# Hybrid layer: local attention, bidirectional gated recurrence and feed-forward block

A Trainium2 kernel in Tile, and a series of changes to it. Each change is traced through the code, then its result is given.

The kernel normalises the input, projects it to attention, recurrent and gate channels, and spills these, the recurrent ones after their scan, to DRAM tiles; later stages read them back for attention, mixing and the feed-forward part. Most float32 products are made from float32r halves: `split` writes a hi and a lo half, and `mm3_steps` issues three matmuls per 128-row block. `Stream` walks the list `specs`: `load_to` fetches raw weights into three "wraw" slots, `split_to` writes pairs, all but one, into three "w" slots, and `next(ls)` returns entry `self.i` and then splits `ls` entries ahead. Under `tc.manual_schedule()` each engine gets its instructions in the order written, and a slot passes to a new tile only after the readers of the old one. The generator `gates` spends 24 steps on each of its 16 weights, three chunks of eight, and the code interleaves these steps with the last recurrent block and with attention.

## The inputs

The reference program's inputs, by name, type and shape:

~~~text
x_prompt: float32 [1, 1024, 1024]
x_sample: float32 [1, 512, 1024]
norm_mix_pre: float32 [1, 1024]
w_in: float32 [1, 1024, 6144]
attn_sink: float32 [1, 8]
conv_w: float32 [1, 4, 1280]
conv_b: float32 [1, 1280]
lru_w_a: float32 [1, 2, 10, 128, 128]
lru_b_a: float32 [1, 2, 1280]
lru_w_i: float32 [1, 2, 10, 128, 128]
lru_b_i: float32 [1, 2, 1280]
lru_lambda: float32 [1, 2, 1280]
w_attn_proj: float32 [1, 1024, 1024]
w_rec_proj: float32 [1, 1280, 1024]
w_out: float32 [1, 1024, 1024]
norm_mix_post: float32 [1, 1024]
norm_ffn_pre: float32 [1, 1024]
w_ffn_in: float32 [1, 1024, 5632]
w_ffn_out: float32 [1, 2816, 1024]
norm_ffn_post: float32 [1, 1024]
~~~

## The kernel

This version passes the check below. Parts that the changes do not touch are left out, as marked.

~~~python
from contextlib import ExitStack
import numpy as np
import concourse.bass as bass
import concourse.tile as tile
from concourse import mybir
from concourse._compat import with_exitstack
F32 = mybir.dt.float32
F32R = mybir.dt.float32r
I32 = mybir.dt.int32
AF = mybir.ActivationFunctionType
ALU = mybir.AluOpType
PSUM = bass.MemoryType.PSUM
DRAM = bass.MemoryType.DRAM
D = 1024
KD = 8
T = 1536
CH = 512
SEQS = ((0, 1024), (1024, 512))
NB = 12
HD = 128
NQ = 8
NKV = 2
GRP = 4
NL = 10
FF = 2816
KF = 22
EPS = 1e-6
SCALE = 1.0 / float(np.sqrt(128.0))
NEG = -1e30
BLK_SEQ = [(0, 8)] * 8 + [(8, 12)] * 4
O_CONVW, O_CONVB, O_BA, O_BI, O_LAM = 0, 40, 50, 70, 90
O_NPRE, O_NPOST, O_NFFN, O_NFPOST, O_SINK = 110, 118, 126, 134, 142
NPAR = 150
# ... lines 34 to 36 left out
class Buf:
    def __init__(self, t, bank=False):
        self.t, self.bank = t, bank
        self.w, self.r = (0.0, None), (0.0, None)
        self.stage, self.free, self.ok = None, True, False
        self.home, self.stale = None, False
    def last(self):
        return max(self.w[0], self.r[0])
class Op:
    def __init__(self, eng, n, fn, reads, writes):
        self.eng, self.n, self.fn, self.reads, self.writes = eng, n, fn, reads, writes
        self.two = len(reads) > 1 and not any(b.bank for b in reads)
class Ring:
    def __init__(self, bufs):
        self.bufs = list(bufs)
        for b in self.bufs:
            b.home = self
    def take(self):
        while not self.bufs:
            yield lambda: self.bufs
        self.bufs.sort(key=Buf.last)
        return self.bufs.pop(0)
    def put(self, b):
        assert b not in self.bufs
        self.bufs.append(b)
class Slot(Buf):
    def __init__(self, pool, tag, shape, types):
        self.pool, self.tag, self.shape, self.types, self.n = pool, tag, shape, types, 0
        super().__init__(self.tile(0))
        self.fo = False
    def tile(self, i):
        self.n += 1
        return self.pool.tile(self.shape, self.types[i], name=f"{self.tag}_{self.n}", tag=self.tag)
    def fresh(self):
        if self.stale:
            self.t, self.stale = self.tile(0), False
    def halves(self):
        yield lambda: self.free
        t, self.free, self.stale = self.tile(1), False, True
        self.parts = [Buf(t[:, j, :]) for j in range(2)]
        for b in self.parts:
            b.w, b.r, b.home = self.w, self.r, self
        return list(self.parts)
    def put(self, b):
        self.parts.remove(b)
        self.w, self.r = max(self.w, b.w, key=lambda x: x[0]), max(self.r, b.r, key=lambda x: x[0])
        self.free = not self.parts
def give(b):
    b.home.put(b)
def get(queue):
    while not queue:
        yield lambda: queue
    return queue.pop(0)
class Sched:
    RATE = {"E": (0.0, 2258.0), "V": (0.155, 960.0), "P": (0.23, 420.0), "A": (0.18, 1200.0)}
    def __init__(self, engines):
        self.engines, self.t = engines, dict.fromkeys(engines, 0.0)
        self.wire, self.programs, self.steps = 0.0, [], 0
    def spawn(self, gen, rank):
        self.programs.append([gen, rank, None])
    def head(self, p):
        while True:
            h = p[2]
            if isinstance(h, Op):
                return h
            if h is not None and not h():
                return None
            self.steps += 1
            try:
                p[2] = next(p[0])
            except StopIteration:
                self.programs.remove(p)
                return None
    def start(self, op, eng):
        def seen(x):
            return x[0] if x[1] == eng else x[0] + 0.1
        return max([self.t[eng]] + [seen(b.w) for b in op.reads]
                   + [max(seen(b.w), seen(b.r)) for b in op.writes])
    def end(self, op, eng, at):
        d = self.RATE[eng][0] + op.n / self.RATE[eng][1]
        if eng == "V" and op.two and "P" in self.t:
            d += min(max(self.t["P"] - at, 0.0), 2 * d) / 2
        return at + d
    def place(self, op):
        if op.eng != "VP":
            return self.start(op, op.eng), op.eng
        v, p = self.start(op, "V"), self.start(op, "P")
        return (p, "P") if self.end(op, "P", p) < self.end(op, "V", v) else (v, "V")
    def run(self):
        while self.programs:
            best, steps = None, self.steps
            for p in list(self.programs):
                op = self.head(p)
                if op is not None:
                    at, eng = self.place(op)
                    if best is None or (at, p[1]) < best[:2]:
                        best = (at, p[1], eng, p, op)
            if best is None:
                if self.programs and steps == self.steps:
                    raise RuntimeError("nothing can be issued")
                continue
            at, _, eng, p, op = best
            op.fn(self.engines[eng])
            if eng == "S":
                self.t["S"] = at + 0.4
                self.wire = max(self.wire, at + 1.3) + op.n * 512 / 300e3
                end = self.wire + 0.7
            else:
                end = self.t[eng] = self.end(op, eng, at)
            for b in op.reads:
                b.r = max(b.r, (end, eng), key=lambda x: x[0])
            for b in op.writes:
                b.w = (end, eng)
            p[2] = None
@with_exitstack
def layer(ctx, tc, xT, par, w_z, w_v, w_g, w_pa, w_prA, w_prB, w_o, w_fi, w_foA, w_foB, rope, cst, yT):
    nc = tc.nc
    pe, act, dve, pool, sp = nc.tensor, nc.scalar, nc.vector, nc.gpsimd, nc.sync
    ctx.enter_context(tc.manual_schedule())
    def f32(ap):
        return ap.bitcast(F32)
    dram = ctx.enter_context(tc.tile_pool(name="dram", bufs=1, space=DRAM))
    qsp = [dram.tile([128, T], F32, name=f"qsp{h}", tag=f"qsp{h}") for h in range(NQ)]
    ksp = [dram.tile([128, T], F32, name=f"ksp{h}", tag=f"ksp{h}") for h in range(NKV)]
    vsp = dram.tile([128, NB, 256], F32, name="vsp", tag="vsp")
    rsp = [dram.tile([128, T], F32, name=f"rsp{h}", tag=f"rsp{h}") for h in range(NL)]
    gsp = [dram.tile([128, T], F32, name=f"gsp{h}", tag=f"gsp{h}") for h in range(16)]
    asp = [[dram.tile([128, GRP, CH], F32, name=f"asp{h}_{c}", tag=f"asp{h}_{c}") for c in range(3)]
           for h in range(NKV)]
    const = ctx.enter_context(tc.tile_pool(name="const", bufs=1))
    P_ = const.tile([128, NPAR], F32, name="par")
    ones = const.tile([128, 128], F32, name="ones")
    dve.memset(ones, 1.0)
    lru = const.tile([128, 4, 20], F32, name="lru")
    negc, halfc = lru[:, 0, :], lru[:, 1, :]
    eps_t = const.tile([128, 1], F32, name="eps_t")
    dve.memset(eps_t, EPS)
    def rstd_from(ps, out, t, evac=None):
        act.activation(out, ps, AF.Abs_reciprocal_sqrt, bias=eps_t, scale=1.0 / D)
        if evac:
            act.activation(evac[0], evac[1], AF.Copy, scale=evac[2])
        dve.scalar_tensor_tensor(out=t, in0=ps, scalar=D * EPS, in1=out, op0=ALU.add, op1=ALU.mult)
        dve.scalar_tensor_tensor(out=t, in0=t, scalar=-0.5 / D, in1=out, op0=ALU.mult, op1=ALU.mult)
        dve.scalar_tensor_tensor(out=out, in0=t, scalar=1.5, in1=out, op0=ALU.add, op1=ALU.mult)
    def softplus_const(pl):
        def t(nm):
            return pl.tile([128, 20], F32, name=nm, bufs=1)
        ay, kf, f, e, w, w2, p, r = (t(x) for x in ("ay", "kf", "fr", "ee", "ww", "w2", "pp", "rr"))
        ki = pl.tile([128, 20], I32, name="ki", bufs=1)
        lam = P_[:, O_LAM:O_LAM + 20]
        dve.tensor_scalar(out=ay, in0=lam, scalar1=-1.0, scalar2=None, op0=ALU.mult)
        dve.tensor_tensor(out=ay, in0=ay, in1=lam, op=ALU.max)
        dve.tensor_scalar(out=ay, in0=ay, scalar1=87.0, scalar2=None, op0=ALU.min)
        dve.tensor_scalar(out=kf, in0=ay, scalar1=LOG2E, scalar2=None, op0=ALU.mult)
# ... lines 191 to 218 left out
        dve.tensor_tensor(out=p, in0=p, in1=w, op=ALU.add)
        dve.tensor_scalar(out=r, in0=lam, scalar1=-1.0, scalar2=0.0, op0=ALU.mult, op1=ALU.max)
        dve.scalar_tensor_tensor(out=r, in0=p, scalar=2.0, in1=r, op0=ALU.mult, op1=ALU.add)
        dve.tensor_scalar(out=negc, in0=r, scalar1=-8.0, scalar2=None, op0=ALU.mult)
        dve.tensor_scalar(out=halfc, in0=r, scalar1=4.0, scalar2=None, op0=ALU.mult)
    wp = ctx.enter_context(tc.tile_pool(name="wp", bufs=1))
    sides = {}
    def wpair(nm):
        t = wp.tile([128, 2, 1024], F32R, name=nm, tag="w", bufs=3)
        return t[:, 0, :], t[:, 1, :]
    def split(x, hi, lo, eng):
        act.activation(hi, x, AF.Copy)
        eng.tensor_tensor(out=lo, in0=x, in1=f32(hi), op=ALU.subtract)
    class Stream:
        def __init__(self, specs):
            self.specs, self.raws, self.hls = specs, {}, {}
            self.nl = self.ns = self.i = 0
        def load_to(self, j):
            while self.nl < min(j, len(self.specs)):
                src = self.specs[self.nl][0]
                n = src.shape[1]
                r = wp.tile([128, 1024], F32, name=f"wr{self.nl}", tag="wraw", bufs=3)
# ... lines 241 to 243 left out
        def split_to(self, j):
            while self.ns < min(j, len(self.specs)):
                self.load_to(self.ns + 1)
                _, alloc, eng = self.specs[self.ns]
                x = self.raws.pop(self.ns)
                n = x.shape[1]
                hi, lo = alloc(f"w{self.ns}")
                split(x, hi[:, :n], lo[:, :n], eng)
                self.hls[self.ns] = (hi, lo)
                self.ns += 1
        def next(self, ls=2):
            self.split_to(self.i + 1)
            w = self.hls.pop(self.i)
            self.i += 1
            self.ahead(ls)
            return w
        def ahead(self, ls=2):
            self.split_to(self.i + ls)
            self.load_to(self.ns + 3)
    def mm3(ps, ws, rhs, start=True, stop=True):
        for _ in mm3_steps(ps, ws, rhs, start, stop):
            pass
    def mm3_steps(ps, ws, rhs, start=True, stop=True):
        n = len(ws)
        for k, (wh, wl) in enumerate(ws):
            xh, xl = rhs[k]
            pe.matmul(ps, wh, xh, start=start and k == 0, stop=False)
            pe.matmul(ps, wh, xl, start=False, stop=False)
            pe.matmul(ps, wl, xh, start=False, stop=stop and k == n - 1)
            yield
    def wk(w, nk=8, m=128):
        return [(w[0][:, k * m:(k + 1) * m], w[1][:, k * m:(k + 1) * m]) for k in range(nk)]
    ZK, ZQ, ZRX, ZRG, ZGA = 0, 2, 10, 20, 30
    cpools = {}
    def bpair(nm):
        t = b0.tile([128, 2, 1024], F32R, name=nm, tag="bw", bufs=1)
        return t[:, 0, :], t[:, 1, :]
    specs = [(w_v[j], wpair, pool) for j in range(2)] + [(w_z[ZK], wpair, pool), (w_z[ZK + 1], bpair, pool)]
    specs += [(w_z[ZQ + j], wpair, pool) for j in range(NQ)]
    for n in range(NL):
        specs += [(w, wpair, pool) for w in [w_z[ZRX + n]] + [w_g[i] for i in range(n - 1, n) if n] + [w_z[ZRG + n]]]
    specs += [(w_z[ZGA], wpair, pool), (w_g[NL - 1], wpair, pool)]
    specs += [(w_z[ZGA + j], wpair, pool) for j in range(1, 16)]
    specs += [(w_prB[0][:, :1024], wpair, pool), (w_prB[0][:, 1024:], wpair, pool)]
    ws = Stream(specs)
    top = ctx.enter_context(tc.tile_pool(name="top", bufs=1, side="right"))
    top.tile([128, 104], F32, name="top")
    hp_cm = tc.tile_pool(name="hp", bufs=1, side="right")
    hp = hp_cm.__enter__()
    cs = hp.tile([128, 512], F32, name="cst")
    ident = cs[:, 0:128]
    mask = cs[:, 128:512]
    X1 = [hp.tile([128, 2, CH], F32, name=f"x1_{k}", tag=f"h{k}_2") for k in range(0, KD, 2)]
    H = [[hp.tile([128, 2, CH], F32R, name=f"h{k}_{c}", tag=f"h{k}_{c}") for k in range(KD)] for c in range(2)]
    def hs(c, lo=0, hi=CH):
        return [(H[c][k][:, 0, lo:hi], H[c][k][:, 1, lo:hi]) for k in range(KD)]
    b0_cm = tc.tile_pool(name="b0", bufs=2, reuse_waits="tile")
    b0 = b0_cm.__enter__()
    ps0_cm = tc.tile_pool(name="ps0", bufs=7, space=PSUM)
    ps0 = ps0_cm.__enter__()
    xs, xp = {}, {}
    def load_x(c, k0, k1, t0=0, t1=CH):
        for k in range(k0, k1, 2):
            if (c, k) not in xp:
                xp[c, k] = X1[k // 2] if c == 1 else b0.tile([128, 2, CH], F32, name=f"x{c}_{k}", tag="x", bufs=4)
                xs[c, k], xs[c, k + 1] = xp[c, k][:, 0, :], xp[c, k][:, 1, :]
            sp.dma_start(xp[c, k][:, :, t0:t1],
                         xT[k * 128:(k + 2) * 128, c * CH + t0:c * CH + t1].rearrange("(a p) t -> p a t", p=128))
    load_x(0, 0, KD, 0, 256)
    ws.load_to(2)
    sp.dma_start(P_, par)
    load_x(0, 0, KD, 256, CH)
    ws.load_to(4)
    load_x(1, 0, KD)
    rope_t = b0.tile([32, 2, 1024], F32, name="rope_t", bufs=1)
    sp.dma_start(rope_t, rope)
    sp.dma_start(cs, cst)
    def sq_tile(c, k):
        return b0.tile([128, CH], F32, name=f"sq{c}_{k}", tag="sq", bufs=3)
    def stats_steps(c, t0=0, t1=CH):
        acc = b0.tile([128, CH], F32, name=f"acc{c}_{t0}", tag="acc")[:, t0:t1]
        sq = None
        for k in range(KD + 1):
            if k > 1:
                dve.tensor_tensor(out=acc, in0=acc, in1=sq, op=ALU.add)
            if k < KD:
                sq = sq_tile(c, k)[:, t0:t1] if k else acc
                act.activation(sq, xs[c, k][:, t0:t1], AF.Square)
            yield acc
    def stats_in(c):
        *_, acc = stats_steps(c)
        return acc
    def st_tile(c):
        return ps0.tile([128, CH], F32, name=f"pst{c}", tag="st", bufs=1)
    def rstd_of(c, ps, n):
        rstd = b0.tile([128, CH], F32, name=f"rstd{c}", tag="rstd")[:, :n]
        rstd_from(ps[:, :n], rstd, b0.tile([128, CH], F32, name=f"nt{c}", tag="nt", bufs=1)[:, :n])
        return rstd
    def rstd_in(c, acc, n=CH):
        ps = st_tile(c)
        pe.matmul(ps[:, :n], ones, acc, start=True, stop=True)
        return rstd_of(c, ps, n)
    def norm_steps(c, rstd, t0=0, t1=CH, engs=(pool, dve, pool)):
        for k in range(KD + 1):
            if k < KD:
                hf = b0.tile([128, CH], F32, name=f"hf{c}_{k}", tag="hf", bufs=3)[:, :t1 - t0]
# ... lines 350 to 356 left out
    def norm_in(*a, **kw):
        for _ in norm_steps(*a, **kw):
            pass
    def rope_copy(ps, n=CH):
        st = b0.tile([128, CH], F32, name="qst", tag="qst", bufs=6)[:, :n]
        act.activation(st, ps[:, :n], AF.Copy)
        return st
    def rope_store(st, dst, t0, n=CH):
        sw = b0.tile([32, CH], F32, name="qsw", tag="qsw", bufs=1)[:, :n]
# ... lines 366 to 369 left out
        dve.tensor_tensor(out=st[0:32, :], in0=st[0:32, :], in1=sw, op=ALU.add)
        pool.dma_start(dst[:, t0:t0 + n], st)
    def v_blocks(*bs):
        xr = []
# ... lines 374 to 376 left out
        ps = [ps0.tile([128, 256], F32, name=f"psv{b}", tag="z") for b in bs]
# ... lines 378 to 380 left out
        for p, b in zip(ps, bs):
            st = b0.tile([128, 256], F32, name="vst", tag="vst", bufs=3)
            act.activation(st, p, AF.Copy)
            act.dma_start(vsp[:, b, :], st)
    def k_evac(ps, t0, n):
        st = [rope_copy(ps[j], n) for j in range(2)]
        yield
        for j in range(2):
            rope_store(st[j], ksp[j], t0, n)
        yield
    def k_parts(t0, n):
        ps = [ps0.tile([128, CH], F32, name=f"psk{j}_{t0}", tag="z") for j in range(2)]
        c, o = t0 // CH, t0 % CH
        yield from zip(*(mm3_steps(ps[j][:, :n], wk(wkq[j]), hs(c, o, o + n)) for j in range(2)), strict=True)
        yield k_evac(ps, t0, n)
    *_, acc = stats_steps(0, 0, 256)
    rstd = rstd_in("0a", acc, 256)
    wvt = [ws.next(0) for _ in range(2)]
    wkq = []
    for k, (_, acc) in enumerate(zip(norm_steps(0, rstd, 0, 256, (dve, dve)), stats_steps(0, 256, CH), strict=True)):
        if k in (2, 4):
            wkq.append(ws.next(0))
    st1 = stats_steps(1)
    for _ in range(4):
        next(st1)
    v_blocks(0, 1)
    for k, evac in enumerate(k_parts(0, 256)):
# ... lines 408 to 415 left out
    for k, evac in enumerate(k_parts(256, 256)):
        if k == 2:
            rstd = rstd_in(1, acc)
            for i, _ in enumerate(norm_steps(1, rstd)):
                if i % 2 and i > 2:
                    next(st2)
    evac1 = evac
    for _, evac in zip(range(KD + 1), k_parts(CH, CH), strict=True):
        pass
    *_, acc = st2
    next(evac0)
    next(evac1)
    H.append([hp.tile([128, 2, CH], F32R, name=f"h{k}_2", tag=f"h{k}_2") for k in range(KD)])
    v_blocks(4, 5)
    rstd = rstd_in(2, acc)
    next(evac)
    norm_in(2, rstd)
    next(evac0)
    next(evac1)
    list(evac)
    v_blocks(6, 7)
    v_blocks(8, 9, 10, 11)
    ws.ahead(2)
    for evac in k_parts(2 * CH, CH):
        pass
    list(evac)
    softplus_const(b0)
    for dst in qsp:
        w = ws.next()
        for c in range(3):
            ps = ps0.tile([128, CH], F32, name=f"psq{c}", tag="z")
# ... lines 447 to 450 left out
    la_cm = tc.tile_pool(name="la", bufs=1, reuse_waits="tile")
    la = la_cm.__enter__()
    psA_cm = tc.tile_pool(name="psA", bufs=8, space=PSUM, reuse_waits="tile")
    psA = psA_cm.__enter__()
    rx = la.tile([128, 2048], F32, name="rx")
    pool.memset(rx[:, 0:2], 0.0)
    pool.memset(rx[:, 1026:1028], 0.0)
    pool.memset(rx[:, 1540:1541], 0.0)
    RXC = (2, 514, 1028)
    RXS = ((0, 0, 1024), (1026, 1024, 512))
    def products(nm, n, w):
        for c in range(3):
            ps = psA.tile([128, CH], F32, name=f"{nm}{n}_{c}", tag="z")
            mm3(ps, wk(w), hs(c))
            yield c, ps
    def conv(n):
        xc = la.tile([128, T], F32, name=f"xc{n}", tag="xc")
        xh = la.tile([128, T], F32R, name=f"xh{n}", tag="xh")
        xl = la.tile([128, T], F32R, name=f"xl{n}", tag="xl")
# ... lines 470 to 481 left out
    def chain_gates(n, w, xc, xh, xl):
        R, I = {}, {}
        for d in range(2):
            for j, (nm, dic, off) in enumerate((("r", R, O_BA), ("i", I, O_BI)), 2 * d):
                dic[d] = la.tile([128, T], F32, name=f"{nm}{n}_{d}", tag=f"{nm}{d}")
                for c in range(3):
                    ps = psA.tile([128, CH], F32, name=f"pg{n}_{j}_{c}", tag="z")
                    mm3(ps, [(w[0][:, j * 128:(j + 1) * 128], w[1][:, j * 128:(j + 1) * 128])],
                        [(xh[:, c * CH:(c + 1) * CH], xl[:, c * CH:(c + 1) * CH])])
                    act.activation(dic[d][:, c * CH:(c + 1) * CH], ps, AF.Sigmoid,
                                   bias=P_[:, off + d * NL + n:off + d * NL + n + 1])
            dve.tensor_tensor(out=I[d], in0=I[d], in1=xc, op=ALU.mult)
        return R, I
    def chain_coeffs(n, R, I):
        S = {}
        for d in range(2):
            S[d] = la.tile([128, T], F32, name=f"s{n}_{d}", tag=f"s{d}")
            act.activation(S[d], R[d], AF.Tanh, scale=halfc[:, d * NL + n:d * NL + n + 1])
        for d in range(2):
            act.activation(R[d], R[d], AF.Exp, scale=negc[:, d * NL + n:d * NL + n + 1])
        for d in range(2):
            act.activation(S[d], S[d], AF.Sqrt)
        return S
    def chain_scan(n, R, I, S):
        for d in range(2):
            dve.tensor_tensor(out=I[d], in0=I[d], in1=S[d], op=ALU.mult)
            dve.scalar_tensor_tensor(out=I[d], in0=R[d], scalar=1.0, in1=I[d], op0=ALU.add, op1=ALU.mult)
        for d in range(2):
            for s0, sl in SEQS:
                o, a, u = (x[:, s0:s0 + sl] for x in (S[d], R[d], I[d]))
                if d == 1:
                    o, a, u = o[:, ::-1], a[:, ::-1], u[:, ::-1]
                dve.tensor_tensor_scan(out=o, data0=a, data1=u, initial=0.0, op0=ALU.mult, op1=ALU.add)
    def chain_out(n, S, gel, eng=pool):
        eng.tensor_tensor(out=S[0], in0=S[0], in1=S[1], op=ALU.add)
        eng.tensor_tensor(out=gel, in0=S[0], in1=gel, op=ALU.mult)
        pool.dma_start(rsp[n], gel)
    xs_n, gels = None, {}
    for n in range(NL):
        for c, ps in list(products("prx", n, ws.next())):
            act.activation(rx[:, RXC[c]:RXC[c] + CH], ps, AF.Copy)
        if n:
            R, I = chain_gates(n - 1, ws.next(), *xs_n)
            S = chain_coeffs(n - 1, R, I)
        prg = list(products("prg", n, ws.next()))
        xs_n = conv(n)
        gels[n] = la.tile([128, T], F32, name=f"gel{n}", tag="gel", bufs=3)
        for c, ps in prg:
            act.activation(gels[n][:, c * CH:(c + 1) * CH], ps, AF.Gelu_apprx_tanh)
        if n:
            chain_scan(n - 1, R, I, S)
            chain_out(n - 1, S, gels.pop(n - 1))
    def gates():
        for j in range(16):
            w = ws.next()
            for c in range(3):
                ps = cpools["zps"](f"pgt{j}_{c}")
                for _ in mm3_steps(ps, wk(w), hs(c)):
                    yield
                st = cpools["zst"](f"gst{j}_{c}")
                act.activation(st, ps, AF.Copy)
                pool.dma_start(gsp[j][:, c * CH:(c + 1) * CH], st)
    ga = gates()
    cpools["zps"] = lambda nm: psA.tile([128, CH], F32, name=nm, tag="z")
    cpools["zst"] = lambda nm: la.tile([128, CH], F32, name=nm, tag="gel", bufs=3)
    ZA = 50
    for i in range(24):
        next(ga)
    R, I = chain_gates(NL - 1, ws.next(), *xs_n)
    S = chain_coeffs(NL - 1, R, I)
    for i in range(24, 48):
        next(ga)
    chain_scan(NL - 1, R, I, S)
    for i in range(48, ZA):
        next(ga)
    chain_out(NL - 1, S, gels.pop(NL - 1), dve)
    psA_cm.__exit__(None, None, None)
    la_cm.__exit__(None, None, None)
    b1_cm = tc.tile_pool(name="b1", bufs=2, reuse_waits="tile")
    b1 = b1_cm.__enter__()
    ps1_cm = tc.tile_pool(name="ps1", bufs=1, space=PSUM, reuse_waits="tile")
    ps1 = ps1_cm.__enter__()
    psz_cm = tc.tile_pool(name="psz", bufs=3, space=PSUM, reuse_waits="tile")
    psz = psz_cm.__enter__()
    CHB = [(0, 5), (3, 8), (8, 12)]
    GROUPS = [(kv, c) for c in range(3) for kv in range(2)]
    LD_AT = ((1, "s", 1), (1, "p", 1), (2, "t", 1), (2, "s", 2), (3, "p", 0), (3, "p", 2), (0, "t", 1))
    def att_load(kv, c):
        b_lo, b_hi = CHB[c]
        nb = b_hi - b_lo
        def load(nm, src):
            r = b1.tile([128, 640], F32, name=f"{nm}{kv}{c}", tag="braw", bufs=2)
            n = src.shape[1] * (src.shape[2] if len(src.shape) > 2 else 1)
            sp.dma_start(r[:, :n] if len(src.shape) == 2 else r[:, :n].rearrange("p (b d) -> p b d", d=128), src)
            return r[:, :n]
        def qsrc(g):
            return qsp[kv * GRP + g][:, c * CH:(c + 1) * CH]
        def q_split(g):
            qh = b1.tile([128, 2, CH], F32R, name=f"qh{kv}{c}{g}", tag="qh", bufs=6)
            split(qr[g], qh[:, 0, :], qh[:, 1, :], dve)
            qs.append(qh)
# ... lines 583 to 586 left out
        vh = b1.tile([128, 2, 640], F32R, name=f"vh{kv}{c}", tag="vh", bufs=2)
# ... lines 588 to 596 left out
        kh = b1.tile([128, 2, 640], F32R, name=f"kh{kv}{c}", tag="kh", bufs=1)
# ... lines 598 to 604 left out
    def att_scores(kv, c, b, d, out):
        s0, s1 = BLK_SEQ[b]
        w0, w1 = max(b - 1, s0), min(b + 2, s1)
        n = (w1 - w0) * 128
        mo = (w0 - (b - 1)) * 128
        sm = b1.tile([128, 4, 8], F32, name=f"sm{kv}{b}", tag="sm", bufs=4)[:, :, :GRP]
        Ps = []
        for g in range(GRP):
            ps = ps1.tile([128, 384], F32, name=f"pss{kv}{b}{g}", tag="s", bufs=2)
# ... lines 614 to 618 left out
            p = b1.tile([128, 384], F32, name=f"p{kv}{b}{g}", tag="p", bufs=5)
            dve.tensor_tensor_reduce(out=p[:, :n], in0=ps[:, :n], in1=mask[:, mo:mo + n], scale=SCALE,
                                     scalar=P_[:, O_SINK + kv * GRP + g:O_SINK + kv * GRP + g + 1],
                                     op0=ALU.add, op1=ALU.max, accum_out=sm[:, 0, g:g + 1])
            dve.tensor_scalar(out=sm[:, 0, g:g + 1], in0=sm[:, 0, g:g + 1], scalar1=-1.0, scalar2=None, op0=ALU.mult)
            act.activation(p[:, :n], p[:, :n], AF.Exp, bias=sm[:, 0, g:g + 1], accum_out=sm[:, 1, g:g + 1])
# ... lines 625 to 634 left out
    def att_trans(kv, c, b, w0, w1, Ps, d, out):
        pts = []
        for j in range(w1 - w0):
            pt = ps1.tile([128, 512], F32, name=f"pt{kv}{b}{j}", tag="t", bufs=2)
            for g in range(GRP):
                pe.transpose(pt[:, g * 128:(g + 1) * 128], Ps[g][:, j * 128:(j + 1) * 128], ident)
            p2 = b1.tile([128, 2, 512], F32R, name=f"p2{kv}{b}{j}", tag="p2", bufs=3)
# ... lines 642 to 646 left out
    def att_pv(kv, c, b, w0, w1, pts, d):
        ps = ps1.tile([128, 512], F32, name=f"po{kv}{b}", tag="o", bufs=1)
# ... lines 649 to 653 left out
        st = b1.tile([128, GRP, 128], F32, name=f"ast{kv}{b}", tag="ast", bufs=2)
        act.activation(st, ps.rearrange("p (g q) -> p g q", q=128), AF.Copy)
        pool.dma_start(asp[kv][c][:, :, (b - 4 * c) * 128:(b - 4 * c + 1) * 128], st)
    def attention():
        d = None
        ld = att_load(*GROUPS[0])
        for _ in range(7):
            d = next(ld)
            yield
        s1 = None
        for i, (kv, c) in enumerate(GROUPS):
            for b in range(4 * c, 4 * c + 4):
                def steps(gen, kind, b=b - 4 * c):
                    nonlocal ld, d
                    for x, _ in enumerate(gen):
                        if (b, kind, x) == (1, "s", 1) and i + 1 < len(GROUPS):
                            ld = att_load(*GROUPS[i + 1])
                        if (b, kind, x) in LD_AT and ld:
                            d = next(ld) or d
                        yield
                o1, o2 = [], []
                if s1 is not None:
                    yield from steps(att_trans(*s1, o2), "t")
                if b == 4 * c:
                    for x in ld:
                        d = x or d
                    ld = None
                yield from steps(att_scores(kv, c, b, d, o1), "s")
                s1 = o1[0]
                if o2:
                    yield from steps(att_pv(*o2[0]), "p")
                else:
                    yield from range(2)
        o2 = []
# ... lines 688 to 690 left out
    A_STEPS = 7 + 6 * 16 + 68 + 68 + 3
    Z0, Z_STEPS = 90, 13 * 24
    A_FIRST = (51, 62, 66, 71, 76, 81, 86)
    cpools["zps"] = lambda nm: psz.tile([128, CH], F32, name=nm, tag="z")
    cpools["zst"] = lambda nm: b1.tile([128, CH], F32, name=nm, tag="gst", bufs=2)
    ia = 0
    for i in range(ZA, Z0):
        next(ga)
        if i in A_FIRST:
            next(at)
            ia += 1
    for i in range(Z_STEPS - Z0):
        next(ga)
        while (ia - 7) * (Z_STEPS - Z0) < (i + 1) * (A_STEPS - 7) and ia < A_STEPS:
            next(at, None)
            ia += 1
    for _ in at:
        pass
    b1_cm.__exit__(None, None, None)
    pre_cm = tc.tile_pool(name="pre", bufs=1, reuse_waits="tile")
    pre = ctx.enter_context(pre_cm)
    SLOT = ([128, 2, CH], (F32R, F32))
    B = [Slot(pre, f"bo{i}", *SLOT) for i in range(8)]
    A = {i: Slot(pre, f"ao{i}", *SLOT) for i in range(18, 28)}
    pre2_cm = tc.tile_pool(name="pre2", bufs=1, reuse_waits="tile")
    pre2 = pre2_cm.__enter__()
    def ar_src(c, k):
        return asp[k // GRP][c][:, k % GRP, :] if k < NQ else rsp[k - NQ][:, c * CH:(c + 1) * CH]
    raws, n_split = [], 0
    cpools["zst"] = lambda nm: pre2.tile([128, CH], F32, name=nm, tag="gst", bufs=2)
    def ar_load():
        k = (len(raws) + 8) % 18
        r = pre2.tile([128, CH], F32, name=f"arr{k}", tag="arr", bufs=4)
        sp.dma_start(r, ar_src(2, k))
        raws.append((k, r))
    for i in range(3 * 24):
        next(ga, None)
        if i % 4 == 0:
            while len(raws) < min(18, i // 4 + 3):
                ar_load()
        if i % 4 == 3:
            k, r = raws[n_split]
            u = (B[k] if k < 8 else A[10 + k]).t
            split(r, u[:, 0, :], u[:, 1, :], dve)
            n_split += 1
# ... lines 736 to 741 left out
    cp = ctx.enter_context(tc.tile_pool(name="cp", bufs=1, side="right", reuse_waits="tile"))
    psC = ctx.enter_context(tc.tile_pool(name="psC", bufs=1, space=PSUM, reuse_waits="tile"))
    for i in range(18):
        A[i] = Slot(cp, f"ao{i}", *SLOT)
    S = Sched({"E": pe, "V": dve, "P": pool, "A": act, "S": sp})
    for b in [A[i] for i in range(18, 28)] + B:
        b.stage, b.free = "pre", False
    def f32ring(nm, n):
        return Ring([Buf(cp.tile([128, CH], F32, name=f"{nm}{i}")) for i in range(n)])
    CO, HB, LD, TA, TB, NM, TW = (f32ring(nm, n) for nm, n in
                              (("co", 4), ("hb", 2), ("ld", 2), ("ta", 4), ("tb", 2), ("nm", 3), ("tw", 2)))
    PS = Ring([Buf(psC.tile([128, CH], F32, name=f"bk{i}"), True) for i in range(8)])
    def dtiles(nm, n, cs_=range(3)):
        return {(m, c): Buf(dram.tile([128, CH], F32, name=f"{nm}{m}_{c}", tag=f"{nm}{m}_{c}"))
                for m in range(n) for c in cs_}
# ... lines 757 to 759 left out
    def load(dst, src, ap=None, n=CH):
        if isinstance(src, Buf):
            yield lambda: src.ok
            return (yield Op("S", n, lambda e: e.dma_start(dst.t[:, :n], src.t), [src], [dst]))
        yield Op("S", n, lambda e: e.dma_start(dst.t[:, :n], src), [], [dst])
    def store(dst, src, ap=None):
        if isinstance(dst, Buf):
            yield Op("S", CH, lambda e: e.dma_start(dst.t, src.t), [src], [dst])
            dst.ok = True
        else:
            yield Op("S", CH, lambda e: e.dma_start(dst, src.t), [src], [])
    def actv(out, in_, func, R, W, n=CH, **kw):
        yield Op("A", n, lambda e: e.activation(out, in_, func, **kw), R, W)
    def tt(out, a, b, op, R, W, eng="V", n=CH):
        yield Op(eng, n, lambda e: e.tensor_tensor(out=out, in0=a, in1=b, op=op), R, W)
    def hi(x, xap, s, n=CH):
        yield from actv(s.t[:, 0, :n], xap, AF.Copy, [x], [s], n)
    def lo(x, xap, s, n=CH, eng="VP"):
        yield from tt(s.t[:, 1, :n], xap, f32(s.t[:, 0, :n]), ALU.subtract, [x, s], [s], eng, n)
    SEQ = [("Bpr", m) for m in range(KD)] + [("Bpa", m) for m in range(KD)]
    SEQ += [("Apa", q) for q in range(4)] + [("Bwo", m) for m in range(KD)] + [("Apr", q) for q in range(4)]
# ... lines 781 to 785 left out
    QUADS = {"Apa": w_pa, "Awo": w_o}
    def raw_of(kind, i):
        if kind in ("Bpa", "Bwo"):
            return [(w_pa if kind == "Bpa" else w_o)[i]]
        if kind in QUADS:
            return [QUADS[kind][2 * i], QUADS[kind][2 * i + 1]]
# ... lines 792 to 802 left out
    RAW, SR = None, None
    rawq, SQ = [], []
    def wload():
        for kind, i in SEQ[1:]:
            for src in raw_of(kind, i):
                r = yield from RAW.take()
                n = src.shape[1]
                yield Op("S", n, lambda e, r=r, n=n, src=src: e.dma_start(r.t[:, :n], src), [], [r])
                rawq.append((r, n))
    def wsplit(x, xap, n):
        s = yield from SR.take()
        yield from hi(x, xap, s, n)
        yield from lo(x, xap, s, n)
        SQ.append(s)
    def wprep():
        for kind, i in SEQ[1:]:
# ... lines 819 to 826 left out
            if kind == "Apr":
                r2, n, o2 = r1, n1 // 4, n1 // 2
            else:
                r2, n2 = yield from get(rawq)
                n, o2 = n1 // 2, 0
# ... lines 832 to 857 left out
    PROD = 7
    def slot(i, p):
        return A[4 * i + p]
    def t_stage(stage, npair, source, prep=None):
        queue = []
        S.spawn(t_loads(queue, npair, source), 3)
        for p in range(npair):
            yield from t_pair(stage, p, queue, prep)
    def t_loads(queue, npair, source):
        for p in range(npair):
            yield lambda: slot(0, p).free
            for j, n in ((0, 0), (0, 1), (1, 1), (1, 0)):
                x = yield from TA.take()
                yield from source(x, 2 * p + j, n)
                queue.append(x)
    def t_pair(stage, p, queue, prep):
        sl = [slot(i, p) for i in range(PROD)]
        def operand(j, n):
            x = yield from get(queue)
            if prep:
                yield from prep(x, 2 * p + j, n)
            return x
        def sub(o, x, y):
            yield from tt(o.t, x.t, y.t, ALU.subtract, [x, y], [o], "VP")
        def h(x, i):
            yield lambda: sl[i].free
            sl[i].fresh()
            yield from hi(x, x.t, sl[i])
        def l(x, i):
            yield from lo(x, x.t, sl[i])
            sl[i].stage, sl[i].free = stage, False
# ... lines 889 to 916 left out
        def loads():
            for t, k, n in todo:
                yield lambda: t.free
                x = yield from ring.take()
                yield from source(x, k, n)
                ahead.append(x)
# ... lines 923 to 935 left out
    def from_ar(k0, c0):
        def src(x, k, n):
            yield from load(x, ar_src(c0 + n, k0 + k))
        return src
    def from_tiles(ts, c0, k0=0):
        def src(x, k, n):
            yield from load(x, ts[k0 + k, c0 + n])
        return src
    def from_norm(r):
        def prep(x, k, n):
            yield Op("V", CH, lambda e: e.scalar_tensor_tensor(
                out=x.t, in0=x.t, scalar=P_[:, O_NFFN + k:O_NFFN + k + 1], in1=r[n].t, op0=ALU.mult, op1=ALU.mult),
                [x, r[n]], [x])
        return prep
    acc, n_acc = {}, {}
    def square_add(key, srcbuf, srcap):
# ... lines 952 to 954 left out
        if first:
            yield from actv(a.t, srcap, AF.Square, [srcbuf], [a])
        else:
            sq = yield from HB.take()
            yield from actv(sq.t, srcap, AF.Square, [srcbuf], [sq])
# ... lines 960 to 962 left out
    def rstd(a):
        done = []
        S.spawn(rstd_steps(a, done), -1)
        yield lambda: done
# ... lines 967 to 971 left out
        def stt(o, i0, sc, i1, o0, R, W):
            yield Op("V", CH, lambda e: e.scalar_tensor_tensor(out=o.t, in0=i0.t, scalar=sc, in1=i1.t, op0=o0,
                                                               op1=ALU.mult), R, W)
# ... lines 975 to 991 left out
    def first_norm(todo, xroom, aroom, c0, sums, queue):
        xq, aq = [], []
        def x_in(x, k, n):
            c = c0 + n
            yield from load(x, xT[k * 128:(k + 1) * 128, c * CH:(c + 1) * CH])
# ... lines 997 to 999 left out
        for n in range(len(sums)):
            yield lambda: n_acc.get(("mix", c0 + n)) == KD
            r.append(acc["mix", c0 + n])
            yield from rstd(r[n])
        seen = set()
        for _ in todo:
            a, k, n = yield from get(aq)
# ... lines 1007 to 1010 left out
            yield from store(xsp[k, c], b)
            if n not in seen:
                seen.add(n)
                yield from actv(s.t, b.t, AF.Square, [b], [s])
            else:
                yield from actv(a.t, b.t, AF.Square, [b], [a])
                yield from tt(s.t, s.t, a.t, ALU.add, [a, s], [s], "VP")
# ... lines 1018 to 1023 left out
    def proj(gate, first, m, c, src, bank):
# ... lines 1025 to 1027 left out
        yield from tt(g.t, g.t, src.t, ALU.mult, [g, src], [g])
        (PS if bank else CO).put(src)
        if first:
            yield from store(psp[m, c], g)
        else:
            p = yield from HB.take()
            yield from load(p, psp[m, c])
# ... lines 1035 to 1038 left out
    def scaled(key, off, out, m, c, src, bank):
        yield from square_add((key, c), src, src.t)
        w = P_[:, off + m:off + m + 1]
        if bank:
# ... lines 1043 to 1046 left out
            HB.put(o)
        else:
            yield from actv(src.t, src.t, AF.Copy, [src], [src], scale=w)
            yield from store(out[m, c], src)
            CO.put(src)
    def mix_out(m, c, src, bank):
        yield from scaled("mix", O_NPOST, mixsp, m, c, src, bank)
    def f_out(p, m, c, src):
# ... lines 1055 to 1058 left out
        if p == 2:
            old = fin[m, c] = yield from roomy(2 * m + c)
        else:
            old = yield from LD.take()
        yield from load(old, fop[p - 1][m, c])
        yield from tt(old.t, old.t, src.t, ALU.add, [old, src], [old], "VP")
        CO.put(src)
        if p == 2:
            yield from square_add(("f", c), old, old.t)
            yield from actv(old.t, old.t, AF.Copy, [old], [old], scale=P_[:, O_NFPOST + m:O_NFPOST + m + 1])
        else:
            yield from store(fop[p][m, c], old)
            LD.put(old)
# ... lines 1072 to 1080 left out
        def __init__(self, extra, before):
            self.extra, self.before, self.taken, self.done, self.banks = extra, before, False, set(), {}
        def did(self, x):
            return lambda: x in self.done
    def quad_out(J, block, fi=None):
        def add(o, x, i):
            yield J.did(i)
            bank = J.banks[i]
            yield from tt(o.t, x.t, bank.t, ALU.add, [x, bank], [o])
# ... lines 1090 to 1124 left out
    def mm(bank, w, x, first, last):
        (wh, wl), (xh, xl) = w, x
        pe.matmul(bank, wh, xh, start=first, stop=False)
        pe.matmul(bank, wh, xl, start=False, stop=False)
        pe.matmul(bank, wl, xh, start=False, stop=last)
    def hl(b, a=0, n=CH):
        return b.t[:, 0, a:a + n], b.t[:, 1, a:a + n]
    def mm_op(bank, s, col, x, first, last):
        yield Op("E", 3 * CH, lambda e: mm(bank.t, hl(s, col, 128), hl(x), first, last), [s, x], [bank])
    jobs = []
    def quad(stage, npair, block, final, extra=0, fi=None):
        J = Job(extra, jobs[-1] if jobs else None)
# ... lines 1137 to 1173 left out
    def extra_slot(k, n):
        i = 2 * k + n
        return A[4 * (i // 2) + 2 + i % 2]
    def plain(stage, xs, out, final, ready=None):
        bank = yield from PS.take()
        s = None
        for i, x in enumerate(xs):
# ... lines 1181 to 1183 left out
            if ready is None:
                yield from mm_op(bank, s, 128 * (i % 4), x, i == 0, i == len(xs) - 1)
                if i % 4 == 3 or i == len(xs) - 1:
                    SR.put(s)
            else:
                w = ready[i]
                yield Op("E", 3 * CH, lambda e: mm(bank.t, w, hl(x), i == 0, i == len(xs) - 1), [x], [bank])
# ... lines 1191 to 1195 left out
    EO = [0, 2, 4, 6, 1, 3, 5, 7]
# ... lines 1197 to 1235 left out
    ROOM = [4 * i + 3 for i in range(PROD)] + [0, 1, 2, 4, 5, 6, 8, 9, 10, 12, 13, 14, 16, 17, 18, 20, 21]
    tail, fin = {}, {}
    def roomy(i):
        if i // 2 not in tail:
            u = A[ROOM[i // 2]]
            yield lambda: u.fo
            tail[i // 2] = yield from u.halves()
        return tail[i // 2][i % 2]
# ... lines 1244 to 1260 left out
    def b_tail(m, bank):
        o = fin[m, 2] = yield from roomy(40 + m)
        yield from square_add(("f", 2), bank, bank.t)
        yield from actv(o.t, bank.t, AF.Copy, [bank], [o], scale=P_[:, O_NFPOST + m:O_NFPOST + m + 1])
        PS.put(bank)
# ... lines 1266 to 1294 left out
    def last_out(m, c, o, x, r):
        yield from tt(o.t, o.t, r.t, ALU.mult, [o, r], [o], "VP")
        yield from tt(x.t, x.t, o.t, ALU.add, [o, x], [x], "VP")
        yield from store(yT[m * 128:(m + 1) * 128, c * CH:(c + 1) * CH], x)
# ... lines 1299 to 1325 left out
    def start_rest():
        nonlocal RAW, SR
        room = [wp.tile([128, 2, 1024], F32R, name=f"sw{i}", tag="w", bufs=3).rearrange("p a b -> p (a b)")
                for i in range(3)]
        SR = Ring([Buf(t[:, a:a + 1024].rearrange("p (a b) -> p a b", a=2)) for t in room for a in (0, 1024)])
        RAW = Ring([Buf(wp.tile([128, 1024], F32, name=f"rw{i}", tag="wraw", bufs=3)) for i in range(3)])
# ... lines 1332 to 1337 left out
def _wtiles(w, mt=128):
    k, m = w.shape
    return np.ascontiguousarray(
        w.reshape(k // 128, 128, m // mt, mt).transpose(2, 1, 0, 3)).reshape(m // mt, 128, (k // 128) * mt)
def _ktiles(w):
    k, m = w.shape
    return w.reshape(k // 128, 128, m // 128, 128).transpose(2, 0, 1, 3)
def _cat(ts):
    return np.ascontiguousarray(np.concatenate(ts, axis=-1))
def _eo(w):
    t = _ktiles(w)
    return _cat([t[:, k] for j in range(2) for k in range(j, 8, 2)])
def _cols(v):
    return np.ascontiguousarray(v.reshape(-1, 128).T)
def kernel(**inputs):
# ... lines 1353 to 1400 left out
    args = [nc.dram_tensor(n, v.shape, mybir.dt.from_np(v.dtype), kind="ExternalInput").ap() for n, v in arrays.items()]
    args.append(nc.dram_tensor("yT", (D, T), F32, kind="ExternalOutput").ap())
# ... lines 1403 to 1408 left out
~~~

## The check

Each version is built for the chip and then run in the instruction-level simulator with its race detector on. The run must end, and the outputs must be finite and agree with the reference within bounds. A version can fail by a data race (a PSUM bank conflict among them), a semaphore race, a deadlock, NaN or inf, wrong values, a read of memory that it has not written, or a refusal by the build. The simulator fills memory that was never written with NaN and refuses most reads of bytes that still belong to an earlier tile. Tile gives a tile its slot at its first write; tiles of one tag take their slots in the order in which the code first writes them, while other ready work may be reordered; a deadlock over slots is found when the kernel is built.

## Change 1, to the kernel above

~~~diff
--- before.py
+++ after.py
@@ -533,7 +533,7 @@
             chain_out(n - 1, S, gels.pop(n - 1))
     def gates():
         for j in range(16):
-            w = ws.next()
+            w = ws.next(1 if j == 1 else 2)
             for c in range(3):
                 ps = cpools["zps"](f"pgt{j}_{c}")
                 for _ in mm3_steps(ps, wk(w), hs(c)):
@@ -545,11 +545,11 @@
     cpools["zps"] = lambda nm: psA.tile([128, CH], F32, name=nm, tag="z")
     cpools["zst"] = lambda nm: la.tile([128, CH], F32, name=nm, tag="gel", bufs=3)
     ZA = 50
-    for i in range(24):
+    for i in range(36):
         next(ga)
-    R, I = chain_gates(NL - 1, ws.next(), *xs_n)
+    R, I = chain_gates(NL - 1, ws.next(0), *xs_n)
     S = chain_coeffs(NL - 1, R, I)
-    for i in range(24, 48):
+    for i in range(36, 48):
         next(ga)
     chain_scan(NL - 1, R, I, S)
     for i in range(48, ZA):
~~~

The change runs 36 steps of ga instead of 24 before the last chain_gates, and sets the lookahead to 1 for the second weight in gates and to 0 at that chain_gates. Two things are to be checked: whether the order of specs matches the order in which gates and chain_gates call ws.next, and whether the pairs split ahead fit the three "w" slots.

`specs` lists `w_z[ZGA]`, `w_g[NL - 1]`, `w_z[ZGA + 1]` in this order, and `next` hands entries out strictly by `self.i`. One weight of `gates` lasts 3 chunks of 8 steps, so step 25 calls `ws.next` for j = 1 before `chain_gates` has called it. That call returns the pair of `w_g[NL - 1]`.

`chain_gates` reads a gate weight as four blocks, `j * 128:(j + 1) * 128`: two gates times two directions, 512 columns. `split(x, hi[:, :n], lo[:, :n], eng)` fills only those columns of the 1024-column halves, while `wk(w)` cuts eight blocks. At step 29, k = 4, the matmul reads columns 512 to 639, which this tile never wrote and whose bytes still belong to an earlier full-width pair in the slot.

The slots themselves fit: by the end of step 1 all three pairs are split, and lookaheads 1 and 0 add none before step 49. `chain_gates` would also multiply with `w_z[ZGA + 1]`, but values are compared only after the run, and step 29 ends it first with a read of unwritten bytes.

Verdict: it reads memory that it has not written, or goes out of bounds.

Result: the version read memory that it had not written, or went out of bounds.

~~~text
RuntimeError: Attempt to read data for sbuf tensor w42_4504 (id: 383) accessed memory that's potentially conflicting with
  - w12_1764 (line 227, id: 220)
~~~

## Change 2, to the kernel above

~~~diff
--- before.py
+++ after.py
@@ -282,8 +282,8 @@
     specs += [(w_z[ZQ + j], wpair, pool) for j in range(NQ)]
     for n in range(NL):
         specs += [(w, wpair, pool) for w in [w_z[ZRX + n]] + [w_g[i] for i in range(n - 1, n) if n] + [w_z[ZRG + n]]]
-    specs += [(w_z[ZGA], wpair, pool), (w_g[NL - 1], wpair, pool)]
-    specs += [(w_z[ZGA + j], wpair, pool) for j in range(1, 16)]
+    specs += [(w_z[ZGA], wpair, pool), (w_z[ZGA + 1], wpair, pool), (w_g[NL - 1], wpair, pool)]
+    specs += [(w_z[ZGA + j], wpair, pool) for j in range(2, 16)]
     specs += [(w_prB[0][:, :1024], wpair, pool), (w_prB[0][:, 1024:], wpair, pool)]
     ws = Stream(specs)
     top = ctx.enter_context(tc.tile_pool(name="top", bufs=1, side="right"))
@@ -545,11 +545,11 @@
     cpools["zps"] = lambda nm: psA.tile([128, CH], F32, name=nm, tag="z")
     cpools["zst"] = lambda nm: la.tile([128, CH], F32, name=nm, tag="gel", bufs=3)
     ZA = 50
-    for i in range(24):
+    for i in range(36):
         next(ga)
     R, I = chain_gates(NL - 1, ws.next(), *xs_n)
     S = chain_coeffs(NL - 1, R, I)
-    for i in range(24, 48):
+    for i in range(36, 48):
         next(ga)
     chain_scan(NL - 1, R, I, S)
     for i in range(48, ZA):
~~~

The change moves w_z[ZGA + 1] ahead of w_g[NL - 1] in specs and runs 36 steps of ga instead of 24 before the last chain_gates. Two things are to be checked: whether each ws.next receives the weight its caller multiplies with, and whether every "w" slot that the lookahead refills has had its last matmul issued by then.

`specs` now lists `w_z[ZGA]`, `w_z[ZGA + 1]`, `w_g[NL - 1]`, `w_z[ZGA + 2]`, `w_z[ZGA + 3]`. `gates` calls `ws.next` at steps 1 and 25, and `chain_gates` calls it after step 36, so each caller receives its own weight.

At step 25 the lookahead splits `w_z[ZGA + 2]` into the slot of `w_z[ZGA]`, whose 24 steps are written. The call at `chain_gates` then splits `w_z[ZGA + 3]`, a fourth pair for three "w" slots. `w_z[ZGA + 1]` still has 12 steps to come, and the other two holders have had no matmul.

So `act.activation(hi, x, AF.Copy)` waits. The Trainium skill's page "PSUM — Partial Sum Buffer" states that ScalarE's queue is strict FIFO and that matmuls start in program order. The Sigmoids of `chain_gates` therefore stay behind the copy. Of the eight "z" slots, the half-done chunk of `gates` holds one and seven `chain_gates` tiles fill the rest; the eighth waits for a Sigmoid. Steps 37 to 48, which would release `w_z[ZGA + 1]`, stand behind its matmul. The circle is closed.

Verdict: it deadlocks.

Result: the version deadlocked.

~~~text
DeadlockException: Deadlock detected!
Tile w45_4749 (needed by I-4750, InstActivation from kernel.py::230) is waiting for a slot of tag 'w' of pool 'wp' (bufs=3); all of that tag's slots are held by w42_4504, w43_4614, w44_4703.
Tile wr48_4752 (needed by I-4753, InstDMACopy from kernel.py::241) is waiting for a slot of tag 'wraw' of pool 'wp' (bufs=3); all of that tag's slots are held by wr45_4507, wr46_4617, wr47_4706.
Tile pg9_2_1_4793 (needed by I-4794, InstMatmult from kernel.py::270) is waiting for a slot of tag 'z' of pool 'psA' (bufs=8); all of that tag's slots are held by pg9_0_0_4755, pg9_0_1_4760, pg9_0_2_4765, pg9_1_0_4771, pg9_1_1_4776, pg9_1_2_4781, pg9_2_0_4788, pgt1_1_4736.
If the tiles on a line above must be live at the same time, raise bufs= for their tag or give some of them another tag.
[cut]
~~~

## Change 3, to the kernel above

~~~diff
--- before.py
+++ after.py
@@ -282,8 +282,8 @@
     specs += [(w_z[ZQ + j], wpair, pool) for j in range(NQ)]
     for n in range(NL):
         specs += [(w, wpair, pool) for w in [w_z[ZRX + n]] + [w_g[i] for i in range(n - 1, n) if n] + [w_z[ZRG + n]]]
-    specs += [(w_z[ZGA], wpair, pool), (w_g[NL - 1], wpair, pool)]
-    specs += [(w_z[ZGA + j], wpair, pool) for j in range(1, 16)]
+    specs += [(w_z[ZGA], wpair, pool), (w_z[ZGA + 1], wpair, pool), (w_g[NL - 1], wpair, pool)]
+    specs += [(w_z[ZGA + j], wpair, pool) for j in range(2, 16)]
     specs += [(w_prB[0][:, :1024], wpair, pool), (w_prB[0][:, 1024:], wpair, pool)]
     ws = Stream(specs)
     top = ctx.enter_context(tc.tile_pool(name="top", bufs=1, side="right"))
@@ -533,7 +533,7 @@
             chain_out(n - 1, S, gels.pop(n - 1))
     def gates():
         for j in range(16):
-            w = ws.next()
+            w = ws.next(1 if j == 1 else 2)
             for c in range(3):
                 ps = cpools["zps"](f"pgt{j}_{c}")
                 for _ in mm3_steps(ps, wk(w), hs(c)):
@@ -545,11 +545,11 @@
     cpools["zps"] = lambda nm: psA.tile([128, CH], F32, name=nm, tag="z")
     cpools["zst"] = lambda nm: la.tile([128, CH], F32, name=nm, tag="gel", bufs=3)
     ZA = 50
-    for i in range(24):
+    for i in range(36):
         next(ga)
-    R, I = chain_gates(NL - 1, ws.next(), *xs_n)
+    R, I = chain_gates(NL - 1, ws.next(0), *xs_n)
     S = chain_coeffs(NL - 1, R, I)
-    for i in range(24, 48):
+    for i in range(36, 48):
         next(ga)
     chain_scan(NL - 1, R, I, S)
     for i in range(48, ZA):
~~~

The change moves w_z[ZGA + 1] ahead of w_g[NL - 1] in specs, runs 36 steps of ga before the last chain_gates, and shortens the lookahead of two ws.next calls. Two things are to be checked: whether the order of specs equals the order of the ws.next calls, and whether the pair of w_z[ZGA + 1] keeps its "w" slot until its last matmul.

`specs` now lists `w_z[ZGA]`, `w_z[ZGA + 1]`, `w_g[NL - 1]`, `w_z[ZGA + 2]`. The calls come at step 1 (j = 0), step 25 (j = 1), after step 36 (`chain_gates`) and at step 49 (j = 2). These callers want exactly these entries in this order.

At step 1 the lookahead of 2 splits through `w_g[NL - 1]`, filling the three "w" slots. `next(1)` at step 25 and `next(0)` at `chain_gates` ask `split_to` for nothing further, and `load_to` for no new raw tile. The next "w" tile is written at step 49. By then step 48 has issued the last matmul of `w_z[ZGA + 1]`, and the 36 matmuls of `chain_gates` precede it, so three pairs find three finished slots.

ScalarE's queue is strict FIFO, as the Trainium skill's page "PSUM — Partial Sum Buffer" states, and no split is written between step 1 and the Sigmoids. The half-done chunk holds one of eight "z" slots; the 12 tiles of `chain_gates` rotate through seven, each freed by a Sigmoid whose matmuls are already issued.

Verdict: it passes the check.

Result: the version passed the check.

## Change 4, on top of change 3

~~~diff
--- before.py
+++ after.py
@@ -547,7 +547,7 @@
     ZA = 50
     for i in range(36):
         next(ga)
-    R, I = chain_gates(NL - 1, ws.next(0), *xs_n)
+    R, I = chain_gates(NL - 1, ws.next(), *xs_n)
     S = chain_coeffs(NL - 1, R, I)
     for i in range(36, 48):
         next(ga)
~~~

The change restores the default lookahead of 2 at the ws.next call that fetches the weight for the last chain_gates. Two things are to be checked: whether the splits this call issues need only "w" slots whose readers are already issued, and whether the raw tiles that load_to requests fit the three "wraw" slots at that point.

By the end of step 1 of `ga` the three "w" slots hold `w_z[ZGA]`, `w_z[ZGA + 1]` and `w_g[NL - 1]`; `next(1)` at step 25 adds none. The call after step 36 returns `w_g[NL - 1]` and splits two more. `w_z[ZGA + 2]` takes the slot of `w_z[ZGA]`, whose 24 steps are written. `w_z[ZGA + 3]` finds `w_z[ZGA + 1]` with 12 steps left, `w_g[NL - 1]` not yet multiplied, and `w_z[ZGA + 2]` unread until step 49.

"wraw" holds the raws of `w_z[ZGA + 2]` to `w_z[ZGA + 4]`. The first split frees one slot for `w_z[ZGA + 5]`; the load of `w_z[ZGA + 6]` waits on the stuck split.

That split's `act.activation(hi, x, AF.Copy)` heads ScalarE's queue, strict FIFO by the Trainium skill's page "PSUM — Partial Sum Buffer", so no Sigmoid of `chain_gates` passes it. Seven of its tiles plus the half-done chunk of `gates` fill the eight "z" slots. The eighth tile's matmul waits, and matmuls start in program order, so steps 37 to 48 never release `w_z[ZGA + 1]`: a deadlock.

Verdict: it deadlocks.

Result: the version deadlocked.

~~~text
DeadlockException: Deadlock detected!
Tile w45_4747 (needed by I-4748, InstActivation from kernel.py::230) is waiting for a slot of tag 'w' of pool 'wp' (bufs=3); all of that tag's slots are held by w42_4504, w43_4614, w44_4744.
Tile wr48_4752 (needed by I-4753, InstDMACopy from kernel.py::241) is waiting for a slot of tag 'wraw' of pool 'wp' (bufs=3); all of that tag's slots are held by wr45_4507, wr46_4617, wr47_4750.
Tile pg9_2_1_4793 (needed by I-4794, InstMatmult from kernel.py::270) is waiting for a slot of tag 'z' of pool 'psA' (bufs=8); all of that tag's slots are held by pg9_0_0_4755, pg9_0_1_4760, pg9_0_2_4765, pg9_1_0_4771, pg9_1_1_4776, pg9_1_2_4781, pg9_2_0_4788, pgt1_1_4731.
If the tiles on a line above must be live at the same time, raise bufs= for their tag or give some of them another tag.
[cut]
~~~

## Change 5, to the kernel above

~~~diff
--- before.py
+++ after.py
@@ -282,8 +282,8 @@
     specs += [(w_z[ZQ + j], wpair, pool) for j in range(NQ)]
     for n in range(NL):
         specs += [(w, wpair, pool) for w in [w_z[ZRX + n]] + [w_g[i] for i in range(n - 1, n) if n] + [w_z[ZRG + n]]]
-    specs += [(w_z[ZGA], wpair, pool), (w_g[NL - 1], wpair, pool)]
-    specs += [(w_z[ZGA + j], wpair, pool) for j in range(1, 16)]
+    specs += [(w_z[ZGA], wpair, pool), (w_z[ZGA + 1], wpair, pool), (w_g[NL - 1], wpair, pool)]
+    specs += [(w_z[ZGA + j], wpair, pool) for j in range(2, 16)]
     specs += [(w_prB[0][:, :1024], wpair, pool), (w_prB[0][:, 1024:], wpair, pool)]
     ws = Stream(specs)
     top = ctx.enter_context(tc.tile_pool(name="top", bufs=1, side="right"))
~~~

The change moves w_z[ZGA + 1] ahead of w_g[NL - 1] in specs and leaves the loops over ga and the lookaheads as they are. Two things are to be checked: whether the last chain_gates and the second pass of gates each take their own weight from ws.next, and whether the pairs split ahead around that point fit the three "w" slots.

`next` hands out entries strictly by `self.i`, and `specs` now lists `w_z[ZGA]`, `w_z[ZGA + 1]`, `w_g[NL - 1]`. The first 24 steps of `ga` use up `w_z[ZGA]`. Then `chain_gates` calls `ws.next()` and receives `w_z[ZGA + 1]`; step 25, j = 1 in `gates`, receives `w_g[NL - 1]`. The two weights are exchanged.

`chain_gates` reads four blocks of 128 columns of a fully written pair, so it runs on with wrong values. A gate weight has only those 512 columns, and `split(x, hi[:, :n], lo[:, :n], eng)` writes no more, while `wk(w)` cuts eight blocks. At step 29, k = 4, the matmul reads columns 512 to 639. The pair was split at step 1 into the slot of the last `w_z[ZRG + n]`, whose bytes still lie there, and the read is refused.

The slots fit: `w_z[ZGA + 2]` replaces `w_z[ZGA]` after its 24 steps, and `w_z[ZGA + 3]` replaces `w_z[ZGA + 1]` after the 36 matmuls of `chain_gates`. The wrong values would be compared only after the run, which step 29 ends.

Verdict: it reads memory that it has not written, or goes out of bounds.

Result: the version read memory that it had not written, or went out of bounds.

~~~text
RuntimeError: Attempt to read data for sbuf tensor w43_4614 (id: 389) accessed memory that's potentially conflicting with
  - w40_4342 (line 227, id: 373)
~~~
